# A change to a kernel

A Trainium2 kernel in raw Bass. Each change is traced through the code before it is run; then its result is given, and at the end why.

## The inputs

From the reference program:

~~~python
D_MODEL = 1024
BATCH = 1
SEQ = 512
DEPTH = 2
D_MLSTM = D_MODEL
N_MLSTM_HEADS = 4
MLSTM_HEAD_DIM = D_MLSTM // N_MLSTM_HEADS
D_CONV = D_MODEL
N_CONV_GROUPS = 8
D_MIX = D_MLSTM + D_CONV
D_IN_PROJ = 2 * D_MLSTM + 2 * D_CONV
MLSTM_CONV_K = 4
CONFORMER_CONV_K = 31
CHUNK = 128
D_FF = 4 * D_MODEL
N_ADA = 6
EPS = 1e-6
DEPTH_2 = 1
HEAD_DIM = 64
A_HEADS = 8
A_KV_HEADS = 2
IDX_HEADS = 8
IDX_DIM = 64
TOPK_MAX = 256
B_HEADS = 8
B_KV_HEADS = 2
WINDOW = 128
Q_BLOCK = 128
D_FF_2 = 4 * D_MODEL
ROPE_THETA = 10000.0
RMS_EPS = 1e-6
LN_EPS = 1e-6
A_Q = A_HEADS * HEAD_DIM
A_KV = A_KV_HEADS * HEAD_DIM
IDX_Q = IDX_HEADS * IDX_DIM
B_Q = B_HEADS * HEAD_DIM
B_KV = B_KV_HEADS * HEAD_DIM
SPLIT_SIZES = (A_Q, A_KV, A_KV, IDX_Q, IDX_DIM, IDX_HEADS, B_Q, B_KV, B_KV, D_MODEL, D_MODEL)
D_IN = sum(SPLIT_SIZES)
_drawn_inputs = setup_inputs
def setup_inputs(seed=0):
    out = dict(first_inputs(seed))
    for name, value in second_inputs(seed + 1).items():
        if name != "x":
            out[name + "_2"] = value
    return out
def setup_inputs(seed=0):
    import zlib
    import numpy as np
    out = dict(_drawn_inputs(seed))
    spreads = {}
    factors = {'b_conv_m': 4.332,
     'g_mh': 3.299,
     'b_dw': 3.629,
     'b_cn': 6.398,
     'attn_norm_w_2': 5.682,
     'idx_k_norm_w_2': 8.0,
     'idx_k_norm_b_2': 8.0,
     'sinks_2': 33.28,
     'mlp_norm_w_2': 3.331,
     'final_norm_w_2': 8.011}
    for name, (base, spread) in spreads.items():
        noise = np.random.default_rng([zlib.crc32(name.encode()), seed]).standard_normal(out[name].shape)
        drawn = base * np.exp(spread * noise) if base else spread * noise
        out[name] = __import__('jax').numpy.asarray(drawn.astype(out[name].dtype))
    for name, factor in factors.items():
        out[name] = (out[name] * factor).astype(out[name].dtype)
    return out
~~~

## The kernel

This version passes the check below. Parts that the changes do not touch are left out, as marked.

~~~python
from contextlib import ExitStack
import numpy as np
import concourse.bass as bass
from concourse import mybir
ALU = mybir.AluOpType
ACT = mybir.ActivationFunctionType
F32 = mybir.dt.float32
F32R = mybir.dt.float32r
P = 128
T = 512
D = 1024
NT = D // P
LAYERS = 2
HEADS = 4
BLK = T // P
# ... lines 16 to 19 left out
CONV_M, CONV_C = 4, 31
# ... lines 21 to 26 left out
CW = 256
AHEAD = 3
I_GLU, I_XM, I_V, I_Q, I_K, I_GATE, I_Z, I_OUT, I_FF = 0, 16, 24, 26, 28, 30, 32, 40, 56
# ... lines 30 to 35 left out
ADA_FIRST, ADA_GLU, ADA_UNITS, ADA_GROUP = 4, 8, 12, 3
V_BADA, V_GPREM, V_GPOSTM, V_GPREF, V_GPOSTF, V_BCM, V_GMH, V_BDW, V_GCN, V_BCN = 0, 48, 56, 64, 72, 80, 88, 96, 104, 112
V_WCM, V_WDW = 128, 160
PARAM_DMAS = 15
class Signal:
    def __init__(self, sem, layer=0, group=0):
        self.sem, self.layer, self.group = sem, layer, group
class Place:
    def __init__(self, layer=0, group=None):
        self.layer, self.group = layer, group
    def value(self, signal, n):
        v = n
        if signal.layer:
            v = self.layer * signal.layer + v
        if signal.group and self.group is not None:
            v = self.group * signal.group + v
        return v
class Steps:
    def __init__(self, eng, sem):
        self.eng, self.sem, self.n, self.loops, self.began = eng, sem, 0, [], []
    def did(self, instruction):
        instruction.then_inc(self.sem, 1)
        self.n += 1
        return self.n
    def wait(self, n=None):
        v = self.n if n is None else n
        for register, per in self.loops:
            v = register * per + v
        self.eng.wait_ge(self.sem, v)
# ... lines 65 to 72 left out
class Region:
    def __init__(self, tensors, starts):
        self.tensors, self.starts = tensors, starts
    def __getitem__(self, at):
        rows, columns = at
# ... lines 78 to 127 left out
LAYER = layer_plan()
# ... lines 129 to 152 left out
def second_plan():
    plan = Plan(width={4: IK, 5: IK})
    for p, o in enumerate(FIRST_OF):
        if PROJ[p][1] == CW:
# ... lines 157 to 169 left out
def program(nc, w, out):
    ctx = ExitStack()
    with ctx:
# ... lines 173 to 176 left out
        def sem(name):
            return ctx.enter_context(nc.semaphore(name))
        SLOT = NT * T
        AROW, XROW = T + CONV_C - 1, T + CONV_M - 1
        SA, SB_, SC, SD = 0, SLOT, 2 * SLOT, 3 * SLOT
        SE = SD + NT * AROW
        SF = SE + NT * XROW
        SG, SH = SF + SLOT, SF + 2 * SLOT
        starts = [SA, SB_, SC, SD, SE, SF, SG, SH, SH + SLOT]
# ... lines 186 to 195 left out
        with nc.sbuf_tensor("ring_f", [P, RING, KC, CW], F32) as ring_f:
            pass
        ring_low = sb("ring_low", [P, RING, KC, CW], F32R)
        ring_high = sb("ring_high", [P, RING, KC, CW], F32R)
        X = sb("X", [P, NT, T])
        ident = sb("ident", [P, P])
        ones = sb("ones", [P, P])
        upper = sb("upper", [P, P])
        cols = sb("cols", [P, T])
# ... lines 205 to 208 left out
        mod = [sb(f"mod{l}", [P, 48]) for l in range(LAYERS)]
# ... lines 210 to 224 left out
        PB = [ps(f"product{i}") for i in range(4)]
        PM = [ps(f"side{i}") for i in range(4)]
        rb = PM[2][:]
        x_rows = region_f[:, SA:SA + BLK * D].rearrange("p (s d) -> p s d", s=BLK)
        c_rows = va[0:NT, 0, 0:P]
        def gate_weights(slot, n):
            return slot.rearrange("p k c -> p (k c)")[:, 0:n * 8 * HEADS].rearrange("p (a c) -> p a c", a=n)
        def gated(t, a=0, n=AROW):
            return region_f[:, SD + t * AROW + a:SD + t * AROW + a + n]
        def xm(t, a=0, n=XROW):
            return region_f[:, SE + t * XROW + a:SE + t * XROW + a + n]
# ... lines 236 to 241 stand in the diff
                                for k, n in ((2, HEADS), (3, HEADS), (4, 8), (5, HEADS)))
        glf, gb = PM[0][0:HEADS, :], PM[1][0:HEADS, :]
        one_row = ones[0:HEADS, 0:1].to_broadcast([HEADS, T])
        prob = region_f[:, SB_ + 4 * T:SB_ + 8 * T].rearrange("p (j c) -> p j c", j=BLK)
# ... lines 246 to 248 left out
        C4, S4, IKD = tile(SC, 0), tile(SC, 1), tile(SC, 2)
        VT = [tile(SC, 3), tile(SC, 4)]
        score = tile(SC, 5)
        relu_s = [tile(SC, 6), tile(SC, 7)]
        OSB = [tile(SC, 0), tile(SC, 1)]
# ... lines 254 to 266 left out
        out_rows = region_f[:, SC:SC + BLK * D].rearrange("p (s d) -> p s d", s=BLK)
        def AKD(g):
            return tile(SD, 4 + g)
        def BKD(g):
            return tile(SD, 6 + g)
# ... lines 272 to 279 left out
        loaded = [Signal(sem(f"chunk_loaded{s}"), 16 * per, 16 * FF_CHUNKS // RING) for s in range(RING)]
        high_ready = Signal(sem("weight_high_ready"), LAYER_CHUNKS - len(GATE_CHUNKS), FF_CHUNKS)
        low_ready = Signal(sem("weight_low_ready"), LAYER_CHUNKS - len(GATE_CHUNKS), FF_CHUNKS)
        done = Signal(sem("product_done"), LAYER.used[-1], 2 * FF_CHUNKS)
        head_done = Signal(sem("head_product_done"), 3 * HEADS)
# ... lines 285 to 290 stand in the diff
        params_loaded = Signal(sem("params_loaded"), 16 * PARAM_DMAS)
        cols_done = Signal(sem("param_columns_done"), 1)
        ada_loaded = [Signal(sem(f"ada_loaded{b}"), 0, 16 * ADA_GROUP) for b in range(2)]
        ada_used = Signal(sem("ada_used"), 0, ADA_GROUP)
        ada_summed = Signal(sem("ada_summed"), 0, ADA_GROUP)
        ada_cols = Signal(sem("ada_columns"), 0, ADA_GROUP)
# ... lines 297 to 301 left out
        x_ready = Signal(sem("x_ready"), 16)
# ... lines 303 to 397 left out
        out_ready = [Signal(sem(f"result_rows_ready{e}")) for e in range(2)]
        act_sem = sem("scalar_steps")
        dve_sem = sem("vector_steps")
        pool_sem = sem("gpsimd_steps")
        stored = sem("stored")
# ... lines 403 to 408 stand in the diff
            return PM[3] if j % 2 else PM[2 if hd else 1]
        def square(m, t):
            return tile(SH if m == 1 else SF, t)
        def wait(eng, place, signal, n):
            eng.wait_ge(signal.sem, place.value(signal, n))
# ... lines 414 to 426 left out
        def bank(o):
            return PB[o % 4]
        block = ctx.enter_context(nc.Block())
        @block.sync
        def _(sp):
            place = Place()
            def rows_of(ap):
                return ap.rearrange("(k p) c -> p k c", p=P)
            def load(plan, i, src, dst=None):
                wait_used(sp, place, plan, i - RING)
                settled(sp)
                slot = ring_f[:, chunk_slot(i), :, :]
                sp.dma_start(slot if dst is None else dst(slot), src).then_inc(loaded[chunk_slot(i)].sem, 16)
            def load_pair(plan, i, matrix, row, col, between=None):
                for kh in range(2):
                    load(plan, i + kh, rows_of(matrix(row + kh * KC * P, col)))
                    if kh == 0 and between is not None:
                        between()
            def load_ada(layer, columns, k, slot=SG):
                for b in range(2):
                    wait(sp, place, (ada_used, ada_summed)[b], k + 1)
                    settled(sp)
                    src = w["w_ada"][layer, b * 4 * P:(b + 1) * 4 * P, columns]
                    sp.dma_start(ada_raw(slot, b), rows_of(src)).then_inc(ada_loaded[b].sem, 16)
            def unit_cols(unit):
                return slice(unit * T, (unit + 1) * T)
            def load_group(plan, i0, first, second, g, k_ada=None):
                def group_ada(n):
                    if k_ada is not None:
                        load_ada(1, bass.ds(g * (ADA_GROUP * T) + n * T, T), k_ada + n)
                for p in range(4):
                    load_pair(plan, i0 + 2 * p, lambda r, c: first(r, c), 0, g * D + p * CW)
                    if p == 1:
                        group_ada(0)
                for p in range(4):
                    load_pair(plan, i0 + 8 + 2 * p, lambda r, c: second(r, c), g * D, p * CW,
# ... lines 463 to 472 stand in the diff
                           ("g_pre_mlp", V_GPREF), ("g_post_mlp", V_GPOSTF), ("b_conv_m", V_BCM),
                           ("g_mh", V_GMH), ("b_dw", V_BDW), ("g_cn", V_GCN), ("b_cn", V_BCN)]
                def param(dst, src):
                    sp.dma_start(dst, src).then_inc(params_loaded.sem, 16)
                def load_params():
                    for name, at in vectors:
                        src = w[name][l].rearrange("(t p) -> t p", p=P)
                        param(rows[at:at + src.shape[0], 0, :], src)
                    param(rows[0:32, 1, :], w["w_conv_m"][l].rearrange("k (t p) -> (k t) p", p=P))
                    for r, k0, k1, at in ((1, 0, 12, 32), (2, 12, 28, 0), (3, 28, CONV_C, 0)):
                        param(rows[at:at + (k1 - k0) * NT, r, :],
                              w["w_dw"][l, k0:k1].rearrange("k (t p) -> (k t) p", p=P))
# ... lines 485 to 493 stand in the diff
                    load_pair(LAYER, I_XM + 2 * p, w_in, 0, p * CW)
                for i0, name in ((I_V, "w_v"), (I_Q, "w_q"), (I_K, "w_k")):
                    for c in range(2):
                        load(LAYER, i0 + c, w[name][l, 2 * c:2 * c + 2].rearrange("h (k p) e -> p (h k) e", p=P))
                for c, (r0, r1) in enumerate(((0, 2048), (2048, 3072))):
                    n = (r1 - r0) // T
                    load(LAYER, I_GATE + c,
                         w["w_gates"][l, r0:r1, :].rearrange("(a p h) g -> p a (h g)", p=P, h=HEADS),
                         lambda slot: gate_weights(slot, n))
                for p in range(4):
                    load_pair(LAYER, I_Z + 2 * p, w_in, 0, D + p * CW)
                def w_out(r, c):
                    return w["w_out"][l, r:r + KC * P, c:c + CW]
                for p in range(4):
                    load_pair(LAYER, I_OUT + 2 * p, w_out, D, p * CW)
                for p in range(4):
                    load_pair(LAYER, I_OUT + 8 + 2 * p, w_out, 0, p * CW)
                    if l == 0:
                        if p == 0:
                            wait(sp, place, head_done, 3 * HEADS)
                        load_ada(l, unit_cols(ADA_GLU + p), ADA_GLU + p, SB_)
                with sp.Fori(0, FF) as g:
                    place = Place(l, g)
                    load_group(LAYER, I_FF,
                               lambda r, c: w["w_ff1"][l, r:r + KC * P, bass.ds(c, CW)],
                               lambda r, c: w["w_ff2"][l, bass.ds(r, KC * P), c:c + CW],
                               g, ADA_UNITS if l == 0 else None)
                place = Place(l)
            place = Place(LAYERS)
            def w_in_2(n):
                def rows(r, c):
                    return w["w_in_2"][0, r:r + KC * P, c:c + n]
                return rows
            for p, (col, n) in enumerate(PROJ):
                if n == CW:
                    load_pair(SECOND, 2 * p, w_in_2(n), 0, col)
                else:
                    for kh in range(2):
                        load(SECOND, 2 * p + kh, rows_of(w_in_2(n)(kh * KC * P, col)), lambda slot: slot[:, :, 0:n])
                if p == 1:
                    for r, name in enumerate(("attn_norm_w_2", "mlp_norm_w_2", "final_norm_w_2")):
                        src = w[name][0] if r < 2 else w[name]
                        sp.dma_start(rows_2[r * NT:(r + 1) * NT, :],
                                     src.rearrange("(t p) -> t p", p=P)).then_inc(params_2.sem, 16)
                    sp.dma_start(idx_gain, w["idx_k_norm_w_2"][0].rearrange("(g a) -> g a", a=1)).then_inc(params_2.sem, 16)
                    sp.dma_start(idx_move, w["idx_k_norm_b_2"][0].rearrange("(g a) -> g a", a=1)).then_inc(params_2.sem, 16)
                    sp.dma_start(sink_row, w["sinks_2"]).then_inc(params_2.sem, 16)
                    for q in range(4):
                        sp.dma_start(C4[q * 32:(q + 1) * 32, :], w["rope_cos"][:, :]).then_inc(rope_loaded.sem, 16)
                        sp.dma_start(S4[q * 32:(q + 1) * 32, :], w["rope_sin"][:, :]).then_inc(rope_loaded.sem, 16)
            for p in range(4):
                for b, name in enumerate(("w_branch_a_2", "w_branch_b_2")):
                    load(SECOND, J_BRANCH + 2 * p + b, rows_of(w[name][0, :, p * CW:(p + 1) * CW]))
            for p in range(4):
                load_pair(SECOND, J_OUT + 2 * p, lambda r, c: w["w_out_2"][0, r:r + KC * P, c:c + CW], 0, p * CW)
            with sp.Fori(0, FF) as g:
                place = Place(LAYERS, g)
                load_group(SECOND, J_FF,
                           lambda r, c: w["w_up_2"][0, r:r + KC * P, bass.ds(c, CW)],
                           lambda r, c: w["w_down_2"][0, bass.ds(r, KC * P), c:c + CW], g)
            for half in range(2):
                for e in range(2):
                    sp.wait_ge(out_ready[e].sem, 2 * (half + 1))
                sp.dma_start(out[0, :, half * T:(half + 1) * T].rearrange("(s p) d -> p s d", p=P),
                             out_rows[:, :, half * T:(half + 1) * T]).then_inc(stored, 16)
            sp.wait_ge(stored, 32)
        @block.gpsimd
        def _(pool):
            pool.memset(ones[:], 1.0).then_inc(pool_sem, 1)
            pool.memset(ident[:], 0.0).then_inc(pool_sem, 1)
# ... lines 564 to 568 left out
            pool.affine_select(out=ident[:], in_=ident[:], compare_op=ALU.not_equal, fill=1.0, base=0,
# ... lines 570 to 573 left out
            pool.sem_inc(consts.sem, 1)
# ... lines 575 to 579 left out
            def low_part(place, plan, i):
                if i in plan.plain:
                    return
                n = plan.width.get(i, CW)
# ... lines 584 to 593 left out
            class Taps:
                def __init__(self):
                    self.added = 0
                def add(self, place, n):
                    for u in range(self.added, min(self.added + n, TAPS)):
# ... lines 599 to 604 left out
                        pool.tensor_tensor(tile(SC, t), tile(SC, t), tap[u % 4], ALU.add).then_inc(tap_used.sem, 1)
# ... lines 606 to 640 left out
            with pool.Fori(0, FF) as g:
                for i in range(J_FF, J_FF + FF_CHUNKS):
                    low_part(Place(LAYERS, g), SECOND, i)
            sum_squares(place, 2, 1)
        @block.scalar
        def _(act):
            steps = Steps(act, act_sem)
            def high_part(place, plan, i):
                if i in plan.plain:
                    return
                n = plan.width.get(i, CW)
                s = chunk_slot(i)
                wait_loaded(act, place, i)
                act.activation(ring_high[:, s, :, 0:n], ring_f[:, s, :, 0:n], ACT.Copy).then_inc(high_ready.sem, 1)
            class Ahead:
                def __init__(self, plan, made):
                    self.plan, self.made = plan, made
                def of(self, place, i, last=None):
                    upto = i + AHEAD + 1
                    if last is not None:
                        upto = min(upto, last)
                    while self.made < upto:
                        high_part(place, self.plan, self.made)
# ... lines 664 to 670 left out
            def norm_stats(place, m, src, ready):
                for t in range(NT):
                    ready(t)
                    act.activation(square(m, t), src(t), ACT.Square).then_inc(sq_ready.sem, 1)
                square_root_next()
                wait(act, place, sq_summed, m + 1)
                deviation(place, PM[3][:, 0:BLK], D, root_ready)
            def split_high(place, n, move=None):
                for t in range(NT):
# ... lines 680 to 682 left out
                    else:
                        ins = act.activation(tile_r(SA, t), va[:, t % 2, :], ACT.Copy)
                    ins.then_inc(hh_ready.sem, 1)
            def mlp_group(place, plan, ahead, i0, o0, sums=None, last=None):
# ... lines 687 to 697 left out
                else:
                    m, src = sums
# ... lines 700 to 702 left out
                    norm_stats(place, m, src, summed)
            def hidden_high(place, o0, t):
                wait_taken(act, place, o0 + t)
                act.activation(tile_r(SC, t), va[:, t % 2, :], ACT.Copy).then_inc(fh_ready.sem, 1)
            def conv_high(place, t):
                wait(act, place, ca_ready, t + 1)
                act.activation(tile_r(SD, t), tile(SC, t), ACT.Copy).then_inc(cah_ready.sem, 1)
            class Taps:
                def __init__(self):
                    self.made = 0
                def first(self, place):
                    for t in range(SHARED, NT):
                        wait_taken(act, place, o_glua(t))
                        act.activation(tile(SC, t), gated(t, 0, T), ACT.Identity, bias=cols[:, V_BDW + t:V_BDW + t + 1],
                                       scale=cols[:, V_WDW + t:V_WDW + t + 1]).then_inc(tap_first.sem, 1)
                def make(self, place, n):
                    for u in range(self.made, min(self.made + n, TAPS)):
                        k, t = 1 + u // SHARES, SHARED + u % SHARES
                        if u >= 4:
                            wait(act, place, tap_used, u - 3)
                        at = V_WDW + k * NT + t
                        act.activation(tap[u % 4], gated(t, k, T), ACT.Identity,
                                       scale=cols[:, at:at + 1]).then_inc(tap_ready.sem, 1)
                    self.made = min(self.made + n, TAPS)
# ... lines 727 to 738 stand in the diff
                        ahead.of(place, I_GLU + 4 * p + t % 2)
                        wait_done(act, place, LAYER, o_glub(t))
                        act.activation(tile(SC, t), bank(o_glub(t))[:], ACT.Sigmoid).then_inc(taken[o_glub(t) % 4].sem, 1)
                    ahead.of(place, I_GLU + 4 * p + 2)
                    ahead.of(place, I_GLU + 4 * p + 3)
                def silu_short(t):
                    wait(act, place, c4_ready, t + 1)
                    act.activation(tile(SF, t), tile(SF, t), ACT.Silu,
                                   bias=cols[:, V_BCM + t:V_BCM + t + 1]).then_inc(xc_ready.sem, 1)
                taps = Taps()
                wait(act, place, ada_summed, 1 + (ADA_GLU if l == 0 else 2 * ADA_UNITS))
                for t in range(NT):
                    o = O_XM + t
                    ahead.of(place, I_XM + t)
                    wait_done(act, place, LAYER, o)
                    act.activation(tile_r(SG, t), bank(o)[:], ACT.Copy).then_inc(xmh_ready.sem, 1)
                    act.activation(xm(t, CONV_M - 1, T), bank(o)[:], ACT.Copy).then_inc(taken[o % 4].sem, 1)
# ... lines 756 to 760 left out
                for hd in range(HEADS):
                    for t in (2 * hd, 2 * hd + 1):
# ... lines 763 to 766 left out
                        wait_done(act, place, LAYER, o)
                        wait(act, place, xms_ready, t + 1)
                        act.activation(xm(t, CONV_M - 1, T), bank(o)[:], ACT.Copy).then_inc(taken[o % 4].sem, 1)
                    for t in (2 * hd, 2 * hd + 1):
                        wait(act, place, xc_ready, t + 1)
                        act.activation(tile_r(SG, t), tile(SF, t), ACT.Copy).then_inc(xch_ready.sem, 1)
                    taps.make(place, 1)
                for t in range(NT):
                    o = O_Q + t
                    ahead.of(place, I_Q + t // 4)
                    wait_done(act, place, LAYER, o)
                    act.activation(tile(SH, t), bank(o)[:], ACT.Copy).then_inc(taken[o % 4].sem, 1)
                    if t % 4:
                        taps.make(place, 1)
                for hd in range(HEADS):
                    ahead.of(place, I_K + hd // 2)
                    wait_done(act, place, LAYER, O_K + 2 * hd + 1)
                    for t in (2 * hd, 2 * hd + 1):
                        o = O_K + t
                        act.activation(tile(SG, t), bank(o)[:], ACT.Copy).then_inc(taken[o % 4].sem, 1)
                    taps.make(place, 2)
                for j in range(8):
# ... lines 789 to 792 left out
                    for half, signal in ((0, vhalf_ready), (1, taken[o % 4])):
                        hd = 2 * (j % 2) + half
                        at = j // 2 * HEADS + hd
                        act.activation(vtok[:, j // 2, hd * 2 * P:(hd + 1) * 2 * P], bank(o)[:, half * 2 * P:(half + 1) * 2 * P],
                                       ACT.Copy, accum_out=v_sums[:, at:at + 1]).then_inc(signal.sem, 1)
# ... lines 798 to 807 left out
                def conv_square(t):
                    wait(act, place, cxc_ready, t + 1)
                    act.activation(tile(SD, t), tile(SC, t), ACT.Square).then_inc(csq_ready.sem, 1)
                for t in range(NT):
# ... lines 812 to 816 left out
                    wait_done(act, place, LAYER, o)
                    if t == 2:
                        wait(act, place, acol_done, 1)
                        act.activation(am_cols, PM[1][:, 0:2 * BLK * HEADS], ACT.Copy).then_inc(acol_ready.sem, 1)
                    act.activation(tile(SE, t), bank(o)[:], ACT.Sigmoid).then_inc(taken[o % 4].sem, 1)
# ... lines 822 to 837 left out
                def floor_wide(h):
                    wait(act, place, tap_used, TAPS)
                    wait(act, place, floor_spread, h + 1)
                    act.activation(tap[h], PM[1][:], ACT.Copy).then_inc(floor_ready.sem, 1)
                def conv_share(t):
                    o = o_outa(t)
                    wait_done(act, place, LAYER, o)
                    act.activation(tile(SA, t), bank(o)[:], ACT.Copy).then_inc(taken[o % 4].sem, 1)
                def head_squares(h):
                    for e in range(2):
                        t = 2 * h + e
                        wait_taken(act, place, o_head(h, e))
                        act.activation(head_square(t), tile(SG, t), ACT.Square).then_inc(sqn_ready.sem, 1)
# ... lines 851 to 857 left out
                for t in range(NT):
                    wait(act, place, cy_ready, t + 1)
                    act.activation(tile(SC, t), tile(SC, t), ACT.Silu, scale=cols[:, V_GCN + t:V_GCN + t + 1],
                                   bias=cols[:, V_BCN + t:V_BCN + t + 1]).then_inc(ca_ready.sem, 1)
# ... lines 862 to 888 left out
                def head_out_high(t):
                    wait(act, place, hy_ready, t + 1)
                    act.activation(tile_r(SF, t), va[:, t % 2, :], ACT.Copy).then_inc(hyh_ready.sem, 1)
# ... lines 892 to 901 left out
                norm_stats(place, 2, lambda t: X[:, t, :], lambda t: wait(act, place, x_ready, 8 + t + 1))
# ... lines 903 to 910 left out
            norm_stats(place, 0, lambda t: X[:, t, :], lambda t: wait(act, place, x_ready, t + 1))
            split_high(place, 0)
            def swap(src, dst, signal, quadrants=4):
                for q in range(quadrants):
                    p0, p1 = q * 32, (q ^ 1) * 32
                    act.activation(dst[p0:p0 + 32, :], src[p1:p1 + 32, :], ACT.Copy).then_inc(signal.sem, 1)
# ... lines 917 to 926 left out
            act.activation(ik_raw, bank(U_IK)[0:IK, :], ACT.Copy).then_inc(taken[U_IK % 4].sem, 1)
# ... lines 928 to 940 left out
            def token_values(k, o):
                ahead.of(place, 2 * PAIR_OF[o])
                wait_done(act, place, SECOND, o)
                act.activation(relu_s[k], bank(o)[:], ACT.Copy).then_inc(taken[o % 4].sem, 1)
            def values_out(k):
                act.wait_ge(vt_done.sem, k + 1)
                act.activation(VT[k], PM[3][:], ACT.Copy).then_inc(vt_ready.sem, 1)
# ... lines 948 to 973 left out
            def scores_out(u):
# ... lines 975 to 978 left out
                act.activation(PT[u % 4][:, 0:n], PM[2 + u % 2][:, 0:n], ACT.Copy).then_inc(pt_ready[0].sem, 1)
            def out_high(wd):
                act.wait_ge(ot_done.sem, wd + 1)
                o = U_ATT + 2 * wd + 1
                act.activation(ot_part(region_r, SA, wd), bank(o)[:].rearrange("p (j q) -> p j q", j=4),
                               ACT.Copy).then_inc(ot_high.sem, 1)
# ... lines 985 to 999 left out
            for t in range(NT):
# ... lines 1001 to 1003 left out
                act.activation(tile_r(SC, t), va[:, t % 2, :], ACT.Copy).then_inc(mix_high.sem, 1)
# ... lines 1005 to 1007 left out
            norm_stats(place, 1, lambda t: X[:, t, :], summed)
            split_high(place, 1)
            with act.Fori(0, FF - 1) as g:
                steps.enter(g, 0)
                mlp_group(Place(LAYERS, g), SECOND, Ahead(SECOND, J_FF + AHEAD), J_FF, U_FF)
                steps.leave(FF - 1)
            mlp_group(Place(LAYERS, FF - 1), SECOND, Ahead(SECOND, J_FF + AHEAD), J_FF, U_FF,
                      (2, lambda t: X[:, t, :]), J_FF + FF_CHUNKS)
            for t in range(0, NT, 2):
                act.wait_ge(rows_done.sem, t + 1)
                o = U_LAST + t
                act.activation(out_rows[:, :, t * P:(t + 1) * P], bank(o)[:].rearrange("p (s c) -> p s c", s=BLK),
                               ACT.Copy).then_inc(out_ready[0].sem, 1)
        @block.vector
        def _(dve):
# ... lines 1023 to 1025 left out
                while pending:
                    place, k, dst = pending.pop()
                    wait(dve, place, ada_cols, k + 1)
                    settled(dve)
                    steps.did(dve.tensor_copy(dst, PM[1][:, 0:4]))
            def ada_unit(place, k, dst, slot=SG):
                wait(dve, place, ada_summed, k + 1)
                for b in range(2):
                    wait(dve, place, ada_loaded[b], 16 * (k + 1))
                    for kk in range(4):
                        c_col = cact[:, 4 * b + kk:4 * b + kk + 1]
                        if b and kk == 3:
                            ada_take()
                        if b + kk:
                            if kk:
                                steps.wait()
                            else:
                                wait(dve, place, ada_used, k + 2)
                            ins = dve.scalar_tensor_tensor(ada_acc[:] if b and kk == 3 else PM[0][:], ada_raw(slot, b)[:, kk, :],
                                                           c_col, PM[0][:], ALU.mult, ALU.add)
                        else:
                            ins = dve.tensor_scalar(PM[0][:], ada_raw(slot, b)[:, kk, :], c_col, None, ALU.mult)
                        if kk < 3:
                            steps.did(ins)
                        elif b == 0:
                            ins.then_inc(ada_used.sem, 1)
                        else:
                            ins.then_inc(ada_summed.sem, 1)
                pending.append((place, k, dst))
# ... lines 1055 to 1063 left out
                steps.wait()
                dve.scalar_tensor_tensor(y, q, 1.5, y, ALU.add, ALU.mult).then_inc(signal.sem, 1)
            def token_rstd(place, m):
                wait(dve, place, root_ready, m + 1)
                settled(dve)
# ... lines 1069 to 1075 stand in the diff
                def low(t):
                    wait(dve, place, hh_ready, 8 * n + t + 1)
                    dve.scalar_tensor_tensor(tile_r(SB_, t), va[:, t % 2, :], move(t), tile_r(SA, t).bitcast(F32),
                                             ALU.add, ALU.subtract).then_inc(hs_ready.sem, 1)
                value(0)
# ... lines 1081 to 1086 left out
            def residual(place, m, x0, slot, gain):
                token_rstd(place, m)
                for t in range(0, NT, 2):
                    for u in (t, t + 1):
                        if u >= 4:
                            wait(dve, place, x_ready, x0 + u - 3)
                        steps.did(dve.tensor_tensor(PB[u % 4][:], tile(slot, u), rb, ALU.mult))
                    for u in (t, t + 1):
                        steps.wait(steps.n - 1 + u - t)
                        dve.scalar_tensor_tensor(X[:, u, :], PB[u % 4][:], gain(u), X[:, u, :],
                                                 ALU.mult, ALU.add).then_inc(x_ready.sem, 1)
            def mlp_group(place, plan, o0, k0, between=None, dst=lambda t: tile(SE, t)):
                def low(t):
                    wait(dve, place, fh_ready, k0 + t + 1)
                    dve.tensor_tensor(tile_r(SD, t), va[:, t % 2, :], tile_r(SC, t).bitcast(F32),
# ... lines 1102 to 1117 left out
            def clear_y(place):
                steps.did(dve.memset(region_f[:, SE:SE + SLOT], 0.0))
            def conv_pair(place, t0, taps, weight, src, dst, bias, signal, begin=0, end=None):
                end = taps if end is None else end
                steps.wait()
                for k in range(begin, end):
                    for t in (t0, t0 + 1):
                        wk = cols[:, weight + k * NT + t:weight + k * NT + t + 1]
# ... lines 1126 to 1128 left out
                        if k == 0:
                            ins = dve.tensor_scalar(sum_out, src(t, k, T), wk, bias(t), ALU.mult, ALU.add)
                        else:
                            if k > begin:
                                steps.wait(steps.n - 1 if k < taps - 1 or t == t0 else steps.n)
                            ins = dve.scalar_tensor_tensor(sum_out, src(t, k, T), wk, sum_in, ALU.mult, ALU.add)
# ... lines 1135 to 1140 left out
            def long_conv(place, t0, begin=0, end=CONV_C):
                conv_pair(place, t0, CONV_C, V_WDW, gated, SC, lambda t: cols[:, V_BDW + t:V_BDW + t + 1], cv_ready,
                          begin, end)
            def short_conv(place, t0):
                for t in (t0, t0 + 1):
# ... lines 1146 to 1166 stand in the diff
                                                   ALU.add, ALU.mult))
                steps.did(dve.tensor_copy(shift[:, 0:NT], md[:, 0:NT]))
                steps.wait()
                normalise(place, 0, 0, lambda t: scale[:, t:t + 1], lambda t: shift[:, t:t + 1])
                steps.did(dve.memset(region_f[:, SD:SE].rearrange("p (t c) -> p t c", t=NT)[:, :, 0:CONV_C - 1], 0.0))
                steps.did(dve.memset(region_f[:, SE:SF].rearrange("p (t c) -> p t c", t=NT)[:, :, 0:CONV_M - 1], 0.0))
                def modulation(k, slot=SG):
                    if l == 0:
                        ada_unit(place, k, md[:, 4 * k:4 * k + 4], slot)
                def glu(p):
                    for t in (2 * p, 2 * p + 1):
                        o = o_glua(t)
                        wait_taken(dve, place, o_glub(t))
                        wait_done(dve, place, LAYER, o)
                        dve.tensor_tensor(gated(t, CONV_C - 1, T), bank(o)[:], tile(SC, t),
# ... lines 1182 to 1184 left out
                def xm_low(*tiles):
                    for t in tiles:
                        wait(dve, place, xmh_ready, t + 1)
                        dve.tensor_tensor(tile_r(SH, t), xm(t, CONV_M - 1, T), tile_r(SG, t).bitcast(F32),
                                          ALU.subtract).then_inc(xms_ready.sem, 1)
                def xc_low(*tiles):
                    for t in tiles:
                        wait(dve, place, xch_ready, t + 1)
                        dve.tensor_tensor(tile_r(SF, t), tile(SF, t), tile_r(SG, t).bitcast(F32),
# ... lines 1194 to 1249 left out
                for t in range(NT):
                    wait(dve, place, cmean, t + 1)
                    dve.scalar_tensor_tensor(tile(SC, t), PM[t % 2][:], -1.0 / P, tile(SC, t), ALU.mult,
# ... lines 1253 to 1272 left out
                def scaled(h):
# ... lines 1274 to 1276 left out
                    for e in range(2):
                        o = o_head(h, e)
                        dve.tensor_tensor(tile(SG, 2 * h + e), bank(o)[:], tap[h], ALU.mult).then_inc(taken[o % 4].sem, 1)
                def head_gate(h):
                    for t in (2 * h, 2 * h + 1):
                        wait(dve, place, sqn_ready, t + 1)
                        dve.scalar_tensor_tensor(tile(SG, t), tile(SG, t), cols[:, V_GMH + t:V_GMH + t + 1],
                                                 tile(SE, t), ALU.mult, ALU.mult).then_inc(hz_ready.sem, 1)
                def conv_normed(*tiles):
                    for t in tiles:
                        wait(dve, place, crn_ready, t + 1)
                        dve.tensor_tensor(tile(SC, t), tile(SC, t), PB[2 + t % 2][:], ALU.mult).then_inc(cy_ready.sem, 1)
# ... lines 1289 to 1342 left out
                for t in range(NT):
                    if t >= 2:
                        wait(dve, place, hys_ready, t - 1)
                    dve.tensor_tensor(va[:, t % 2, :], tile(SG, t), PM[t // 2][:], ALU.mult).then_inc(hy_ready.sem, 1)
# ... lines 1347 to 1349 left out
                for t in range(NT):
# ... lines 1351 to 1354 left out
                    wait_done(dve, place, LAYER, o)
# ... lines 1356 to 1541 left out
            for t in range(NT + 1):
                if t < NT:
# ... lines 1544 to 1550 left out
                    dve.tensor_tensor(sqt[:, t % 2, :], bank(yb)[:], tile(SG, t), ALU.mult).then_inc(taken[yb % 4].sem, 1)
# ... lines 1552 to 1554 left out
                if t:
                    dve.wait_ge(mix_high.sem, t)
                    dve.tensor_tensor(tile_r(SD, t - 1), va[:, (t - 1) % 2, :], tile_r(SC, t - 1).bitcast(F32),
                                      ALU.subtract).then_inc(mix_split.sem, 1)
            for t in range(NT):
                o = U_OUT + t
                wait_done(dve, place, SECOND, o)
                dve.tensor_tensor(X[:, t, :], bank(o)[:], X[:, t, :], ALU.add).then_inc(taken[o % 4].sem, 1)
            normalise_2(1, 1, NT)
            with dve.Fori(0, FF - 1) as g:
                steps.enter(g, 0)
                mlp_group(Place(LAYERS, g), SECOND, U_FF, 0, dst=lambda t: X[:, t, :])
                steps.leave(FF - 1)
            mlp_group(Place(LAYERS, FF - 1), SECOND, U_FF, 0, dst=lambda t: X[:, t, :])
# ... lines 1569 to 1573 left out
            token_rstd(place, 2)
            for t in range(NT):
                dve.scalar_tensor_tensor(tile(SE, t), X[:, t, :], cols[:, 2 * NT + t:2 * NT + t + 1], rb,
# ... lines 1577 to 1581 left out
        def _(pe):
# ... lines 1583 to 1619 left out
            def spread(dst, columns):
                for s in range(BLK):
                    ins = pe.matmul(dst[:, s * P:(s + 1) * P], columns[:, s:s + 1].to_broadcast([P, P]), ident[:],
# ... lines 1623 to 1634 left out
            def ada_columns(place, k):
                wait(pe, place, ada_summed, k + 2)
                for c in range(4):
                    ins = pe.matmul(PM[1][:, c:c + 1], ada_acc[:, c * P:(c + 1) * P], ones[:, 0:1], start=True, stop=True)
                ins.then_inc(ada_cols.sem, 1)
            def mlp_group(place, plan, i0, o0, k0, between=None):
                h = Need(lambda k: wait(pe, place, hs_ready, 8 + k + 1))
                for p in range(4):
                    use_pair(place, plan, i0 + 2 * p, o0 + 2 * p, (SA, SB_), h)
                f = Need(lambda k: wait(pe, place, fs_ready, k0 + k + 1))
                for p in range(4):
                    use_pair(place, plan, i0 + 8 + 2 * p, o0 + NT + 2 * p, (SC, SD), f)
# ... lines 1647 to 1670 stand in the diff
                    use_pair(place, LAYER, I_GLU + 4 * p + 2, o_glua(2 * p), (SA, SB_), h)
                    if l == 0:
                        ada_columns(place, ADA_FIRST + p)
                for p in range(4):
                    use_pair(place, LAYER, I_XM + 2 * p, O_XM + 2 * p, (SA, SB_), h)
                for i0, o0, ready, slots in ((I_V, O_V, xms_ready, (SG, SH)), (I_Q, O_Q, xcs_ready, (SG, SF)),
                                             (I_K, O_K, xcs_ready, (SG, SF))):
                    x = Need(lambda k: wait(pe, place, ready, k + 1))
                    for c in range(2):
                        use_chunk(place, LAYER, i0 + c,
# ... lines 1681 to 1683 left out
                def value_transposes(j):
# ... lines 1685 to 1688 left out
                    for q in range(4):
                        ins = pe.transpose(bank(O_VT + j)[:, q * P:(q + 1) * P],
                                           xm(4 * (j % 2) + q, CONV_M - 1 + j // 2 * P, P), ident[:])
                    ins.then_inc(vtr_done.sem, 1)
                n = 0
                for i, kinds in ((I_GATE, (0, 1)), (I_GATE + 1, (2,))):
                    wait_loaded(pe, place, i)
                    weights = gate_weights(ring_f[:, chunk_slot(i), :, :], 2 * len(kinds))
                    for a, kind in enumerate(kinds):
                        o0 = (O_Q, O_K, O_V)[kind]
                        for dt in range(2):
                            for hd in range(HEADS):
                                t = 2 * hd + dt
                                wait_taken(pe, place, o0 + t)
                                src = (tile(SH, t), tile(SG, t), xm(t, CONV_M - 1, T))[kind]
                                ins = pe.matmul(PM[0][0:8, :], weights[:, 2 * a + dt, 8 * hd:8 * hd + 8], src,
# ... lines 1705 to 1710 left out
                wait_used(pe, place, LAYER, I_GATE + 1)
                pe.sem_inc(gates_done.sem, 1)
                z = Need(lambda k: None)
                def gate_product(c):
                    use_half(place, LAYER, I_Z + c // 2 * 2, O_Z + c // 2 * 2, (SA, SB_), c % 2, z)
                def conv_mean(t):
# ... lines 1717 to 1724 left out
                    pe.matmul(PM[t % 2][:], ones[:], tile(SC, t), start=True, stop=True).then_inc(cmean.sem, 1)
                def conv_var(t):
# ... lines 1727 to 1729 left out
                    token_sums(PM[2][:, t * BLK:(t + 1) * BLK], tile(SD, t), True, True).then_inc(cvar.sem, 1)
                gate_product(0)
                wait(pe, place, gates_biased, 1)
                pe.matmul(PM[1][0:P - HEADS, :], ident[0:8, HEADS:P], gt, start=True, stop=True).then_inc(fg_done.sem, 1)
# ... lines 1734 to 1737 left out
                for s in range(BLK):
                    for n, row in enumerate((a_row, m_row)):
                        at = (n * BLK + s) * HEADS
                        ins = pe.transpose(PM[1][:, at:at + HEADS], row[:, s * P:(s + 1) * P], ident[0:HEADS, 0:HEADS])
# ... lines 1742 to 1800 left out
                def conv_spread(t):
# ... lines 1802 to 1806 left out
                    spread(PB[2 + t % 2], inv_cols[:, t * BLK:(t + 1) * BLK]).then_inc(crn_ready.sem, 1)
# ... lines 1808 to 1934 left out
            def unit(u):
# ... lines 1936 to 2034 left out
~~~

## The check

Each version is built for the chip and then run in the instruction-level simulator with its race detector on. The run must end, and the outputs must be finite and agree with the reference within bounds. A version can fail by a data race, a semaphore race, a deadlock, NaN or inf, wrong values, a read of memory that it has not written, or a refusal by the build. The simulator fills memory that was never written with NaN and refuses most reads of bytes that still belong to an earlier tile.

## Change 1, to the kernel above

~~~diff
--- before.py
+++ after.py
@@ -236,6 +236,7 @@
         rows = region_f[:, SH:SH + T].rearrange("p (r c) -> p r c", r=4)
         def ada_raw(slot, b):
             return region_f[:, slot + b * 4 * T:slot + (b + 1) * 4 * T].rearrange("p (k c) -> p k c", k=4)
+        FIRST_RAW = [SG, SC, SD, SE]
         vtok = region_f[:, SF:SF + BLK * D].rearrange("p (s c) -> p s c", s=BLK)
         max_row = ada_acc[0:HEADS, :]
         m_row, a_row, gt, gu = (region_f[0:n, SE + k * T:SE + (k + 1) * T]
@@ -285,6 +286,7 @@
         taken = [Signal(sem(f"product_taken{b}"), LAYER_TILES // 4, FF_TILES // 4) for b in range(4)]
         consts = Signal(sem("constants_ready"))
         x_loaded = Signal(sem("x_loaded"))
+        c_loaded = Signal(sem("c_loaded"))
         c_cols = Signal(sem("c_columns"))
         c_act = Signal(sem("c_activated"))
         xt_done = Signal(sem("x_transposed"))
@@ -403,6 +405,8 @@
         passed = sem("waits_passed")
         def chunk_slot(i):
             return i % RING
+        def params_bank(layer):
+            return PM[0] if layer else PB[0]
         def head_square(t):
             return tile(SH, t)
         def score_bank(hd, j):
@@ -463,10 +467,13 @@
                               (lambda: group_ada(2)) if p == 3 else None)
                     if p == 1:
                         group_ada(1)
-            sp.dma_start(x_rows, w["x"][0].rearrange("(s p) d -> p s d", p=P)).then_inc(x_loaded.sem, 16)
-            sp.dma_start(c_rows, w["c"][0].rearrange("(t p) -> t p", p=P)).then_inc(x_loaded.sem, 16)
-            for unit in range(ADA_FIRST):
-                load_ada(0, unit_cols(unit), unit)
+            sp.dma_start(c_rows, w["c"][0].rearrange("(t p) -> t p", p=P)).then_inc(c_loaded.sem, 16)
+            for s in range(BLK):
+                sp.dma_start(x_rows[:, s, :], w["x"][0, s * P:(s + 1) * P, :]).then_inc(x_loaded.sem, 16)
+            def load_first(unit):
+                for b in range(2):
+                    src = w["w_ada"][0, b * 4 * P:(b + 1) * 4 * P, unit_cols(unit)]
+                    sp.dma_start(ada_raw(FIRST_RAW[unit], b), rows_of(src)).then_inc(ada_loaded[b].sem, 16)
             for l in range(LAYERS):
                 place = Place(l)
                 vectors = [("b_ada", V_BADA), ("g_pre_mix", V_GPREM), ("g_post_mix", V_GPOSTM),
@@ -485,9 +492,15 @@
                     param(bgate, w["b_gates"][l].rearrange("(g a) -> g a", a=1))
                 def w_in(r, c):
                     return w["w_in"][l, r:r + KC * P, c:c + CW]
+                if l == 0:
+                    load_first(0)
+                    wait(sp, place, consts, 1)
+                    load_params()
+                    for unit in range(1, ADA_FIRST):
+                        load_first(unit)
                 for p in range(4):
                     load_pair(LAYER, I_GLU + 4 * p, w_in, 0, 3 * D + p * CW)
-                    load_pair(LAYER, I_GLU + 4 * p + 2, w_in, 0, 2 * D + p * CW, load_params if p == 0 else None)
+                    load_pair(LAYER, I_GLU + 4 * p + 2, w_in, 0, 2 * D + p * CW, load_params if l and p == 0 else None)
                     if l == 0:
                         load_ada(l, unit_cols(ADA_FIRST + p), ADA_FIRST + p)
                 for p in range(4):
@@ -727,12 +740,16 @@
             act.wait_ge(consts.sem, 1)
             act.wait_ge(c_cols.sem, 1)
             act.activation(cact[:], PM[0][:, 0:NT], ACT.Silu).then_inc(c_act.sem, 1)
-            for i in range(AHEAD):
-                high_part(Place(), LAYER, i)
+            for t in range(NT):
+                wait(act, Place(), xt_done, t + 1)
+                act.activation(X[:, t, :], PB[t % 4][:], ACT.Copy).then_inc(x_ready.sem, 1)
             for l in range(LAYERS):
                 place = Place(l)
                 ahead = Ahead(LAYER, AHEAD)
                 norm_stats(place, 0, lambda t: X[:, t, :], lambda t: wait(act, place, x_ready, t + 1))
+                if l == 0:
+                    for i in range(AHEAD):
+                        high_part(place, LAYER, i)
                 split_high(place, 0, lambda t: shift[:, t:t + 1])
                 for p in range(4):
                     for t in (2 * p, 2 * p + 1):
@@ -1069,7 +1086,8 @@
                 refine(PM[3], D, BLK, r_small)
                 wait(dve, place, r_ready, m + 1)
             def normalise(place, m, n, gain, move):
-                token_rstd(place, m)
+                if place.layer or m:
+                    token_rstd(place, m)
                 def value(t):
                     dve.scalar_tensor_tensor(va[:, t % 2, :], X[:, t, :], gain(t), rb,
                                              ALU.mult, ALU.mult).then_inc(hv_ready.sem, 1)
@@ -1146,21 +1164,24 @@
                     wait_taken(dve, place, O_XM + t)
                 conv_pair(place, t0, CONV_M, V_WCM, xm, SF, lambda t: zero, c4_ready)
             dve.wait_ge(consts.sem, 1)
-            for t in range(NT):
-                wait(dve, Place(), xt_done, t + 1)
-                dve.tensor_copy(X[:, t, :], PB[t % 4][:]).then_inc(x_ready.sem, 1)
             steps.did(dve.tensor_scalar(neg_ident, ident[0:HEADS, 0:HEADS], -1.0, None, ALU.mult))
             dve.wait_ge(c_act.sem, 1)
-            for k in range(ADA_FIRST):
-                ada_unit(Place(), k, mod[0][:, 4 * k:4 * k + 4])
+            def take_params(place):
+                wait(dve, place, cols_done, 1)
+                src = params_bank(place.layer)
+                steps.did(dve.tensor_copy(cols[:, 0:V_BCN + NT], src[:, 0:V_BCN + NT]))
+                steps.did(dve.tensor_copy(cols[:, V_WCM:V_WDW + CONV_C * NT], src[:, V_WCM:V_WDW + CONV_C * NT]))
+                steps.wait()
+            for k in range(2):
+                ada_unit(Place(), k, mod[0][:, 4 * k:4 * k + 4], FIRST_RAW[k])
+            token_rstd(Place(), 0)
+            for k in range(2, ADA_FIRST):
+                ada_unit(Place(), k, mod[0][:, 4 * k:4 * k + 4], FIRST_RAW[k])
             ada_take()
             for l in range(LAYERS):
                 place = Place(l)
                 md = mod[l]
-                wait(dve, place, cols_done, 1)
-                steps.did(dve.tensor_copy(cols[:, 0:V_BCN + NT], PM[0][:, 0:V_BCN + NT]))
-                steps.did(dve.tensor_copy(cols[:, V_WCM:V_WDW + CONV_C * NT], PM[0][:, V_WCM:V_WDW + CONV_C * NT]))
-                steps.wait()
+                take_params(place)
                 steps.did(dve.tensor_tensor(md[:, 0:16], md[:, 0:16], cols[:, V_BADA:V_BADA + 16], ALU.add))
                 steps.wait()
                 steps.did(dve.scalar_tensor_tensor(scale[:, 0:NT], md[:, 8:16], 1.0, cols[:, V_GPREM:V_GPREM + NT],
@@ -1647,24 +1668,29 @@
                     if between is not None:
                         between(p)
             pe.wait_ge(consts.sem, 1)
-            pe.wait_ge(x_loaded.sem, 32)
+            pe.wait_ge(c_loaded.sem, 16)
             pe.transpose(PM[0][:, 0:NT], c_rows, ident[0:NT, 0:NT]).then_inc(c_cols.sem, 1)
             for t in range(NT):
+                if t == 0:
+                    pe.wait_ge(x_loaded.sem, 16 * BLK)
                 if t >= 4:
                     pe.wait_ge(x_ready.sem, t - 3)
                 for s in range(BLK):
                     ins = pe.transpose(PB[t % 4][:, s * P:(s + 1) * P], x_rows[:, s, t * P:(t + 1) * P], ident[:])
                 ins.then_inc(xt_done.sem, 1)
-            for k in range(ADA_FIRST):
-                ada_columns(Place(), k)
             for l in range(LAYERS):
                 place = Place(l)
                 wait(pe, place, params_loaded, 16 * PARAM_DMAS)
+                if l == 0:
+                    wait(pe, place, x_ready, 5)
                 settled(pe)
                 for r, n in ((0, V_BCN + NT), (1, P), (2, P), (3, (CONV_C - 28) * NT)):
-                    ins = pe.transpose(PM[0][:, r * P:r * P + n], rows[0:n, r, :], ident[0:n, 0:n])
+                    ins = pe.transpose(params_bank(l)[:, r * P:r * P + n], rows[0:n, r, :], ident[0:n, 0:n])
                 ins.then_inc(cols_done.sem, 1)
                 norm_sums(place, 0)
+                if l == 0:
+                    for k in range(ADA_FIRST):
+                        ada_columns(place, k)
                 h = Need(lambda k: wait(pe, place, hs_ready, k + 1))
                 for p in range(4):
                     use_pair(place, LAYER, I_GLU + 4 * p, o_glub(2 * p), (SA, SB_), h)
~~~

### Trace

1. Hunks in order.
- FIRST_RAW names SG, SC, SD and SE as raw slots for units 0 to 3.
- c_loaded is a new semaphore.
- params_bank gives PB[0] in layer 0 and PM[0] in layer 1.
- Sync loads c first, then x as four DMAs. load_first issues two DMAs per unit on ada_loaded[0] and ada_loaded[1], with no wait.
- In layer 0, sync issues unit 0, waits consts, issues the parameters, then units 1 to 3, then chunks.
- Scalar copies X out of PB and increments x_ready. The first high_part calls move after norm_stats.
- normalise skips token_rstd for layer 0, m = 0.
- Vector loses the X copies. It runs units 0 and 1, then token_rstd, then units 2 and 3, ada_take and take_params.
- Tensor waits c_loaded and x_loaded separately, moves the parameter transposes to PB[0] after x_ready 5, and moves ada_columns(0..3) behind norm_sums.

2. Do the raw slots fit? ada_raw spans 2 * 4 * 512 = 4096 columns. SG and SC are 4096 wide. SD to SE is 8 * 542 = 4336, and SE to SF is 8 * 515 = 4120. x_rows fills SA, the m = 0 squares go to SF, and rows uses SH. The footprints are disjoint. c_rows lies in va, whose next printed writer is normalise, far behind c_act.

3. Are the split x and c loads counted properly? c_loaded reaches 16 from one DMA. x_loaded reaches 64 from four, and Tensor waits 16 * BLK = 64. A total leaves no ambiguity. The slices x_rows[:, s, :] are [128, 1024], matching 128 rows of x.

4. Who frees the PB banks during the X transposes? Tensor waits x_ready >= t - 3. At t = 4 that is 1, meaning Scalar has copied tile 0 from PB[0]. At t = 7 it is 4. Scalar's waits are xt_done t + 1, so 1 to 8. Both counters move. The parameter transposes into PB[0] wait x_ready 5, which is the copy of tile 4, the last user of PB[0]. Norm sums go to PM[3], away from Vector's PM[0]. This part holds.

5. Does anyone miss the removed Vector copies? X is now written by Scalar, and Scalar squares it after waiting its own x_ready. Vector's first read of X is in normalise, behind token_rstd's root_ready, which Scalar raises after its squares. Layer-0 x_ready still ends this stage at 8. Operands are PSUM to SBUF on Scalar, which is legal.

6. ada_loaded now has units 0 to 3 in flight. Vector waits `ada_loaded[b], 16 * (k + 1)`: 16 for unit 0, 32 for unit 1. Formerly each load waited ada_used or ada_summed k + 1. Now unit 1's DMA on the same semaphore is issued with no dependence on Vector having passed 16. The Trainium skill's DMA page says completion is not FIFO per issuing engine, and that two in-flight DMAs sharing a semaphore can satisfy an intermediate wait with the wrong increments. Could +1 posts of unit 1 complete unit 0's 16? On hardware, yes. The 15 parameter DMAs between units 0 and 1 make it unlikely for unit 0, but units 1, 2 and 3 go back to back. This is a genuine semaphore hazard. Whether the detector treats DMAs of one sync queue as ordered is not settled by the printed lines.

7. Next, the moved ada_columns. Vector's trip over k:
- ada_unit(0) waits ada_summed 1. Its ada_take finds pending empty. It multiplies through the eight rows, raises ada_summed, and appends k = 0.
- ada_unit(1) waits ada_summed 2. At `if b and kk == 3: ada_take()` pending holds k = 0, so Vector executes `wait(dve, place, ada_cols, k + 1)`, that is ada_cols >= 1.

The only printed increment of ada_cols is at the end of Tensor's ada_columns, and its first call is for k = 0.

8. Where does Tensor stand? Its order in layer 0 is c transpose, X transposes, params_loaded, x_ready 5, parameter transposes, `norm_sums(place, 0)`, then `for k in range(ADA_FIRST): ada_columns(place, k)`. So the question is whether norm_sums finishes without Vector. Its body is left out. What must it contain?
- Vector's token_rstd runs `refine(PM[3], D, BLK, r_small)`, then `wait(dve, place, r_ready, m + 1)`. Another engine must raise r_ready after refine has signalled r_small.
- rb is PM[2], the row broadcast of the rstd. GpSimd cannot touch PSUM. Scalar's norm_stats ends with deviation, before refine, and Scalar then goes on to high_part and split_high, which needs Vector's values. The tool for this broadcast is Tensor's `spread(dst, columns)`.
- On Tensor, norm_sums is the only printed call between cols_done and `h = Need(... hs_ready ...)` in the old order. hs_ready needs normalised values, which need rb. The broadcast must therefore sit inside norm_sums, behind a wait for Vector's refine.

9. The cycle with numbers. Tensor, inside norm_sums(place, 0), has summed the squares, and Scalar has raised root_ready to 1. Tensor then waits for r_small >= 1. That increment comes from refine in `token_rstd(Place(), 0)`, which stands after `for k in range(2)` in Vector's stream. Vector is held in ada_unit(1) at ada_cols >= 1, which Tensor raises only after norm_sums. Neither queue can pass its wait.

10. Can anything else break it? ada_columns(0) waits `ada_summed, k + 2` = 2, which is already met, but the instruction is behind the blocked wait and Tensor's matmuls go in program order. Scalar reaches split_high and waits hv_ready. GpSimd has no part in PSUM. A single unit before token_rstd would find pending empty; the second one makes the wait. The old order had all ada_columns ahead of norm_sums, so it never met this.

11. Remaining places. take_params in layer 0 reads PB[0] behind cols_done; the first GLU product into a PB bank waits hs_ready, which Vector produces after take_params. Layer 1 keeps PM[0]. In layer 0 high_part moves after norm_stats, and its chunk loads do not depend on Vector's progress. load_ada for unit 4 waits ada_used or ada_summed 5, so sync also stalls there, as a consequence of the hang.

12. Weighing. The Vector-Tensor cycle of steps 7 to 9 is met on every schedule, resting on the deduction that norm_sums holds the rstd broadcast. The shared ada_loaded of step 6 is the rival: if the detector treats the DMAs as unordered, it would report a semaphore race earlier. The certain fault ranks first, so the forecast is that the run stops with Vector waiting for ada_cols 1 and Tensor waiting for the refined rstd.

Verdict before the run: it deadlocks (chance of passing: 4 in 100).

### Result

The version failed with a semaphore race.

~~~text
SemaphoreRace: DVE (I-4840) waits for semaphore $120 ada_loaded0 >= 16, which can be met by SP (I-57) (incremented it to 16) and also by SP (I-79) (incremented it to 64): on hardware the wait may pass after either.
~~~

## Trying a fix

Step 6 found it: Sync's `load_first` DMAs share `ada_loaded0`, so I-79, reaching 64, can meet DVE I-4840's wait for 16 meant for I-57. Units 1 to 3 need their own full-count semaphores. The patch also removes the likely cycle of step 9 by putting `token_rstd` after unit 0.

~~~diff
--- before.py
+++ after.py
@@ -294,4 +294,5 @@
         cols_done = Signal(sem("param_columns_done"), 1)
         ada_loaded = [Signal(sem(f"ada_loaded{b}"), 0, 16 * ADA_GROUP) for b in range(2)]
+        first_loaded = [Signal(sem(f"ada_first_loaded{k}")) for k in range(1, ADA_FIRST)]
         ada_used = Signal(sem("ada_used"), 0, ADA_GROUP)
         ada_summed = Signal(sem("ada_summed"), 0, ADA_GROUP)
@@ -474,5 +475,6 @@
                 for b in range(2):
                     src = w["w_ada"][0, b * 4 * P:(b + 1) * 4 * P, unit_cols(unit)]
-                    sp.dma_start(ada_raw(FIRST_RAW[unit], b), rows_of(src)).then_inc(ada_loaded[b].sem, 16)
+                    signal = first_loaded[unit - 1] if unit else ada_loaded[b]
+                    sp.dma_start(ada_raw(FIRST_RAW[unit], b), rows_of(src)).then_inc(signal.sem, 16)
             for l in range(LAYERS):
                 place = Place(l)
@@ -1049,5 +1051,8 @@
                 wait(dve, place, ada_summed, k + 1)
                 for b in range(2):
-                    wait(dve, place, ada_loaded[b], 16 * (k + 1))
+                    if 0 < k < ADA_FIRST:
+                        wait(dve, place, first_loaded[k - 1], 32)
+                    else:
+                        wait(dve, place, ada_loaded[b], 16 * (max(k - ADA_FIRST, -1) + 2))
                     for kk in range(4):
                         c_col = cact[:, 4 * b + kk:4 * b + kk + 1]
@@ -1173,8 +1178,7 @@
                 steps.did(dve.tensor_copy(cols[:, V_WCM:V_WDW + CONV_C * NT], src[:, V_WCM:V_WDW + CONV_C * NT]))
                 steps.wait()
-            for k in range(2):
-                ada_unit(Place(), k, mod[0][:, 4 * k:4 * k + 4], FIRST_RAW[k])
+            ada_unit(Place(), 0, mod[0][:, 0:4], FIRST_RAW[0])
             token_rstd(Place(), 0)
-            for k in range(2, ADA_FIRST):
+            for k in range(1, ADA_FIRST):
                 ada_unit(Place(), k, mod[0][:, 4 * k:4 * k + 4], FIRST_RAW[k])
             ada_take()
~~~

Units 1 to 3 each wait for all 32 increments of their own semaphore. `ada_loaded` reaches 16 for unit 0 and 32 for unit 4, whose loads wait until unit 3 is consumed. Tensor can leave `norm_sums` before Vector needs `ada_cols` 1. The risks are three more semaphores, a left-out wait on `ada_loaded` that still has the old counts, and another fault hidden by the race. Chance of passing: 77 in 100.

The patched version passed the check.

The pass confirms the separate full-count semaphores and the order as patched; it was not run on a chip. The patch cures the race. It gives up starting a later unit's first half before its second has landed, and running unit 1 ahead of `token_rstd`. That reordering rests on the left-out body of `norm_sums`, and no run tested it alone, so the cycle is not proven.

## Why change 1 failed

The rule that decides the case is that a wait for at least a count of DMA increments is safe from an uncounted DMA increment on that semaphore only when that increment is ordered after the wait, or after the increments that the wait counted. The Trainium skill's DMA page agrees: SDMA engines finish independently, and early completions of a later DMA on a shared semaphore can fill an earlier one's count.

In the passing kernel `load_ada` first waited for `ada_used` or `ada_summed` at k + 1, so a unit's load followed Vector's use of the unit before. `load_first` has no such wait. A chip could therefore read raw weights that have not landed.

The trace in hindsight. Step 12 ranked wrongly. It called the cycle certain and the shared `ada_loaded` a mere rival, though the k = 0 wait stands in Vector's stream before the k = 1 `ada_take` on which the cycle depends. Step 6 had the fault but assumed that the 15 parameter DMAs shelter unit 0, and left open whether one sync queue counts as ordering. DMAs in between increment another semaphore and order nothing, and the skill page that step 6 cited denies FIFO completion per issuer. Setting `load_first` beside `load_ada`, which waits `k + 1`, shows which ordering the change removed.

No run showed the cycle of steps 7 to 9. It stays likely, resting on an inferred body of `norm_sums`. The patched version does not have it, since `token_rstd` now stands before the unit whose `ada_take` needs `ada_cols`.

To carry over. When a change lets several DMAs go out without the consumer's release between them, check every wait for a partial total on their shared semaphore; other DMAs issued between them and a common issuing queue do not order their completions. Place such a race against a suspected deadlock by which wait the consumer's stream reaches first.
